# A change to a kernel

A Trainium2 kernel in raw Bass. Each change is traced through the code before it is run; then its result is given, and at the end why.

## The inputs

From the reference program:

~~~python
D_MODEL = 1024
BATCH = 1
SEQ = 1024
DEPTH = 1
DEC_BATCH = 1
DEC_SEQ = 32
PAST_LEN = 128
CHUNK = 64
D_MIX = D_MODEL
HEAD_DIM = 64
ATTN_WIDTH = D_MIX // 2
N_HEADS = ATTN_WIDTH // HEAD_DIM
N_KV_HEADS = 2
GQA_REP = N_HEADS // N_KV_HEADS
WINDOW = 128
WIN_CHUNKS = WINDOW // CHUNK
WIN_KEEP = WINDOW
ATTN_SCALE = HEAD_DIM ** -0.5
NEG_BIG = -1e30
GMLP_WIDTH = D_MIX - ATTN_WIDTH
GMLP_CHUNK = 128
GMLP_GROUPS = 4
GMLP_GROUP_DIM = GMLP_WIDTH // GMLP_GROUPS
Q_COLS = N_HEADS * HEAD_DIM
KV_COLS = N_KV_HEADS * HEAD_DIM
IN_COLS = Q_COLS + 2 * KV_COLS + 2 * GMLP_WIDTH
SPLITS = (Q_COLS, Q_COLS + KV_COLS, Q_COLS + 2 * KV_COLS, Q_COLS + 2 * KV_COLS + GMLP_WIDTH)
D_FF = -(-8 * D_MODEL // (3 * 256)) * 256
kernel_name = "hybrid_swa_sink_gmlp_streaming_step"
_drawn_inputs = setup_inputs
def setup_inputs(seed: int = 0) -> dict:
    key = jax.random.key(seed)
    ks = jax.random.split(key, 20)
    f32 = jnp.float32
    nrm = lambda k, shape, s: (jax.random.normal(k, shape, f32) * s)
    return {
        "x_prompt": nrm(ks[0], (BATCH, SEQ, D_MODEL), 1.0),
        "x_sample": nrm(ks[1], (DEC_BATCH, DEC_SEQ, D_MODEL), 1.0),
        "cache_attn_k": nrm(ks[2], (DEPTH, DEC_BATCH, WIN_KEEP, N_KV_HEADS, HEAD_DIM), 1.0),
        "cache_attn_v": nrm(ks[3], (DEPTH, DEC_BATCH, WIN_KEEP, N_KV_HEADS, HEAD_DIM), 1.0),
        "g_mix": 1.0 + nrm(ks[4], (DEPTH, D_MODEL), 0.05),
        "w_in": nrm(ks[5], (DEPTH, D_MODEL, IN_COLS), D_MODEL ** -0.5),
        "attn_sinks": nrm(ks[6], (DEPTH, N_HEADS), 0.5),
        "gmlp_ln_g": 1.0 + nrm(ks[7], (DEPTH, GMLP_WIDTH), 0.05),
        "gmlp_ln_b": nrm(ks[8], (DEPTH, GMLP_WIDTH), 0.02),
        "gmlp_w_spatial": nrm(ks[9], (DEPTH, GMLP_GROUPS, GMLP_CHUNK, GMLP_CHUNK), GMLP_CHUNK ** -0.5),
        "gmlp_b_spatial": 1.0 + nrm(ks[10], (DEPTH, GMLP_GROUPS, GMLP_CHUNK), 0.1),
        "w_out": nrm(ks[11], (DEPTH, D_MIX, D_MODEL), D_MIX ** -0.5),
        "g_ffn": 1.0 + nrm(ks[12], (DEPTH, D_MODEL), 0.05),
        "w_gate": nrm(ks[13], (DEPTH, D_MODEL, D_FF), D_MODEL ** -0.5),
        "w_up": nrm(ks[14], (DEPTH, D_MODEL, D_FF), D_MODEL ** -0.5),
        "w_down": nrm(ks[15], (DEPTH, D_FF, D_MODEL), D_FF ** -0.5),
        "g_final": 1.0 + nrm(ks[16], (D_MODEL,), 0.05),
    }
def setup_inputs(seed=0):
    import zlib
    import numpy as np
    out = dict(_drawn_inputs(seed))
    spreads = {}
    factors = {'attn_sinks': 8.0, 'gmlp_ln_b': 2.955}
    for name, (base, spread) in spreads.items():
        noise = np.random.default_rng([zlib.crc32(name.encode()), seed]).standard_normal(out[name].shape)
        drawn = base * np.exp(spread * noise) if base else spread * noise
        out[name] = __import__('jax').numpy.asarray(drawn.astype(out[name].dtype))
    for name, factor in factors.items():
        out[name] = (out[name] * factor).astype(out[name].dtype)
    return out
~~~

## The kernel

This version passes the check below. Parts that the changes do not touch are left out, as marked.

~~~python
from contextlib import ExitStack
import concourse.bass as bass
from concourse import mybir
F32 = mybir.dt.float32
F32R = mybir.dt.float32r
ALU = mybir.AluOpType
ACT = mybir.ActivationFunctionType
AX_X = mybir.AxisListType.X
P = 128
D = 1024
SEQ, DEC = 1024, 32
TOK = SEQ + DEC
ROWS = SEQ // P + 1
SAMPLE = ROWS - 1
# ... lines 15 to 17 left out
KT = D // P
# ... lines 19 to 33 left out
KH = KT // 2
# ... lines 35 to 53 left out
SAMPLE_RUN = -(-STEPS // 4)
SAMPLE_TURNS = {(0, 3): 2, (0, 5): 2, (1, 1): 2, (1, 2): 2, (1, 3): 2, (1, 4): 1,
                (3, 0): 2, (3, 2): 2, (3, 4): 2, (4, 0): 2, (4, 2): 2, (4, 3): 1}
EARLY_SLOTS, LATE_SLOTS = 4, 2
RAW_LOADS = {(1, 2): range(4, 6), (1, 5): range(6, 8), (2, 1): range(8, 10), (2, 3): range(10, 11),
             (3, 5): range(11, 13), (4, 1): range(13, 15), (4, 3): range(15, 17), (5, 0): range(17, 19),
             (5, 2): range(19, 21), (5, 4): range(21, 22)}
def raw_slot(r):
    return (r % EARLY_SLOTS, r // EARLY_SLOTS + 1) if r < CHUNKS else (
        EARLY_SLOTS + (r - CHUNKS) % LATE_SLOTS, (r - CHUNKS) // LATE_SLOTS + 1)
def raws_before(n, g):
    return sum(c for at, c in SAMPLE_TURNS.items() if at < (n, g))
PIECES = 4
LAST_ORDER = [0, 2, 4, 6, 8, 1, 3, 5, 7]
LAST_TILE = LAST_ORDER[-1]
PROJ = [("v", 0), ("g", 0), ("g", 1), ("g", 2), ("g", 3), ("u", 0), ("u", 1),
        ("k", 0), ("q", 0), ("q", 1), ("q", 2), ("q", 3), ("u", 2), ("u", 3)]
LATE_U = 12
PROJ_BLOCKS = [(0, 0), (1, 0), (0, 1), (1, 1), (0, 2), (1, 2)] + [
    (t, b) for t in range(2, len(PROJ)) for b in range(BLOCKS)]
N_PROJ = len(PROJ)
N_BLOCKS = len(PROJ_BLOCKS)
ATTN_BLOCK = PROJ_BLOCKS.index((PROJ.index(("q", 1)), 0))
def proj_bank(n):
    return n % 4 if n < ATTN_BLOCK else n % 2
def bank_blocks_before(n):
    return n - 3 if n < ATTN_BLOCK else n - 1
STAGE = 3
UNIT_WOUT = N_PROJ
UNIT_FFN = UNIT_WOUT + KT
UNITS = 5 * PAIRS
def last_block(t):
    return max(n for n, (tt, _) in enumerate(PROJ_BLOCKS) if tt == t) + 1
def make_schedule():
    s = [("front", 0), ("front", 1), ("back", 0), ("front", 2), ("split", 0), ("back", 1),
         ("front", 3), ("back", 2), ("split", 1), ("front", 4), ("back", 3), ("front", 5),
         ("block", 0, 0), ("back", 4), ("front", 6), ("block", 0, 1), ("back", 5), ("front", 7),
         ("evac", 0), ("block", 1, 0), ("back", 6), ("front", 8), ("block", 1, 1), ("back", 7),
         ("evac", 1), ("block", 2, 0), ("back", 8), ("block", 2, 1), ("evac", 2),
         ("block", 3, None), ("evac", 3), ("block", 4, None), ("evac", 4), ("split", 2),
# ... lines 94 to 100 stand in the diff
        if q1 <= t < q1 + PAIRS:
            first = 5 * (t - q1) + 2 * b
            s += [("block", n, 0), ("tick", first), ("block", n, 1), ("evac", n)]
            if b < 2:
                s.append(("tick", first + 1))
        elif n == N_BLOCKS - 3:
            s += [("block", n, 0), ("tick", UNITS), ("block", n, 1), ("evac", n), ("tick", UNITS + 1)]
        elif n == N_BLOCKS - 2:
            s += [("block", n, 0), ("tick", UNITS + 2), ("block", n, 1), ("evac", n), ("cat", 0), ("cat", 1)]
        else:
            s.append(("block", n, None))
            if n == 6:
                s.append(("consts",))
            for what, at in turn.items():
                if at == n:
                    s.append(("turn",) + what)
            s.append(("evac", n))
        for g in range(GROUPS):
            if n == 3 * g + 8:
                s.append(("affine", g))
            if n == 3 * g + 11:
                s.append(("mix", g))
        if b == BLOCKS - 1 and t + 2 < N_PROJ:
            s.append(("split", t + 2))
        if b == BLOCKS - 1 and t == LATE_U:
            s.append(("late",))
        if n in w_out_after:
            s.append(("split", UNIT_WOUT + w_out_after[n]))
    s += [("cat", 2), ("split", UNIT_WOUT + 7)]
    for i in range(3, ROWS):
        s.append(("cat", i))
    return s
SCHEDULE = make_schedule()
STAGED = [item[1] for item in SCHEDULE if item[0] == "split"]
PLACE = {unit: n for n, unit in enumerate(STAGED)}
def side_parts(item):
    kind = item[0]
    if kind == "consts":
        return ["tril", "cache"]
    if kind == "turn":
# ... lines 141 to 171 left out
def build(nc, a, o):
    x_rows = [a["x_prompt"][0, P * i:P * i + P, :] for i in range(SAMPLE)] + [a["x_sample"][0]]
    y_rows = [o["y_prompt"][0, P * i:P * i + P, :] for i in range(SAMPLE)] + [o["y_sample"][0]]
    with ExitStack() as ctx:
# ... lines 176 to 185 left out
        h_late = sb("h_late", [P, 2, KT, BLK_W[2]], F32R)
        h_first = sb("h_first", [P, 2, KT, BLK_W[0]], F32R)
        h_mid = sb("h_mid", [P, 2, KT, BLK_W[1]], F32R)
        h_blocks = [h_first, h_mid, h_late]
        wbuf_at = -(-nc.sbuf_base // 32) * 32
        wbuf = sb("wbuf", [P, KT * 2 * D], F32R)
        stage_at = -(-nc.sbuf_base // 32) * 32
        stage = sb("stage", [P, STAGE, D])
        gain = sb("gain", [P, D])
# ... lines 195 to 236 left out
        w_hl = wbuf[:, :].rearrange("p (s h c) -> p s h c", s=KT, h=2)
        def place(name, shape, at, dt=F32):
            return nc.alloc_sbuf_tensor_at(name, shape, dt, offset=at)
        sample_cat = place("sample_cat", [P, KT, 2, DEC], trans_at, F32R)
        xb = place("xb", [P, KH, P], trans_at + 2048)
        y_ring = [place("y_even", [P, D], work_at + 57344), place("y_odd", [P, D], trans_at + 4096)]
        xn_ffn = place("xn_ffn", [P, D], wsp_at)
        xa = place("xa", [P, KT, P], stage_at)
# ... lines 245 to 251 left out
        x_sample = place("x_sample", [P, KT, DEC], h_at + 63488)
        sample_gu = place("sample_gu", [DEC, 2, 2, P], h_at + 64512)
        sample_h = place("sample_h", [DEC, 2, P], h_at + 66560)
        w_stage = [place("w_stage_even", [P, 2, KT, P], wbuf_at), place("w_stage_odd", [P, 2, KT, P], wbuf_at + 16384)]
# ... lines 256 to 271 left out
        y_even = place("y_acc_even", [P, TILES, D], work_at + 40960)
        y_odd = place("y_acc_odd", [P, TILES, D], work_at)
        raw = [y_odd[:, x, :].rearrange("p (e c) -> p e c", e=2) for x in range(EARLY_SLOTS)]
        raw += [y_odd[:, 2 * x:2 * x + 2, 0:512] for x in range(LATE_SLOTS)]
        y_sample = place("y_acc_sample", [DEC, D], work_at + 57344)
        du = place("down_u", [P, TILES, 512], trans_at)
        resid = [place("resid_0", [P, D], wsp_at), place("resid_1", [P, D], stage_at + 8192)]
        y_scratch = nc.dram_tensor("y_scratch", [TOK, D], F32)
# ... lines 280 to 282 left out
        def y_row(i):
            return y_ring[i % 2][row_parts(OUT_ORDER[i]), :]
        def y_acc_row(i):
            return y_sample[:, :] if i == SAMPLE else [y_even, y_odd][i % 2][:, i // 2, :]
# ... lines 287 to 291 left out
        ps = ctx.enter_context(nc.psum_tensor("ps", [P, 8, 512], F32))
# ... lines 293 to 305 left out
        y_out = sem("y_out")
        last_squared = sem("last_squared")
        last_begun = sem("last_begun")
        last_scaled = sem("last_scaled")
# ... lines 310 to 350 left out
        y_added = sem("y_added")
# ... lines 352 to 410 left out
        tile_done = sem("tile_done")
        group_done = sem("group_done")
        u_copied = sem("u_copied")
        c11_ready = sem("c11_ready")
        u2_down = sem("u2_down")
        c12_begun = sem("c12_begun")
        c12_added = sem("c12_added")
        c21_begun = sem("c21_begun")
        c21_added = sem("c21_added")
        q_copied = sem("q_copied")
        q_summed = sem("q_summed")
        c22_u_added = sem("c22_u_added")
        sample_added = sem("sample_added")
        block = ctx.enter_context(nc.Block())
        def unit_landed(eng, n):
            eng.wait_ge(stage_landed[PLACE[n] % STAGE], 32 * (PLACE[n] // STAGE + 1))
        def unit_stage(n):
            return stage[:, PLACE[n] % STAGE, :]
        def unit_parts(n):
            if n < N_PROJ:
                return w_hl[:, 6 + n % 2, 0, :], w_hl[:, 6 + n % 2, 1, :]
            return w_hl[:, n - UNIT_WOUT, 0, :], w_hl[:, n - UNIT_WOUT, 1, :]
        def trans_user_before(t):
            users = [x for x in range(t) if PROJ[x][0] in "vgu" and x % 2 == t % 2]
            return users[-1] if users else None
        def turned_pair(r):
            b = 4 + 2 * (r % 2)
            return ps[:, b:b + 2, :].rearrange("p b (k t) -> p (b k) t", t=P)
        def unit_of(u):
            j, p = divmod(u, 5)
            return j, ([2 * p, 2 * p + 1] if p < 4 else [SAMPLE])
        def unit_shape(u):
            j, rows = unit_of(u)
            return (j, P, 2, P) if len(rows) == 2 else (j, DEC, 1, DEC + DH)
        def stat(tensor, u):
            j, n, tiles, keys = unit_shape(u)
            return tensor[0:n, u % 4, :].rearrange("p (h x) -> p h x", h=2)[:, :, 0:tiles]
        def prob(u):
            j, n, tiles, keys = unit_shape(u)
            return probs[0:n, u % 3, :, :].rearrange("p (h x) c -> p h x c", h=2)[:, :, 0:tiles, 0:keys]
        def score(u):
# ... lines 452 to 457 stand in the diff
        def tile_finished(eng, n, t):
            if t == TILES - 1:
                eng.wait_ge(group_done, groups_with(n, GROUPS_A_FORM - 1))
            else:
                eng.wait_ge(tile_done, (TILES - 1) * n + t + 1)
        @block.sync
        def _(sp):
            w_in = a["w_in"][0].rearrange("(k p) c -> p k c", p=P)
            w_out = a["w_out"][0]
            w_gate = a["w_gate"][0].rearrange("(k p) c -> p k c", p=P)
            w_up = a["w_up"][0].rearrange("(k p) c -> p k c", p=P)
            w_down = a["w_down"][0].rearrange("(f p) c -> p f c", p=P)
            act_rows = act_scratch.ap().rearrange("n p t -> p n t")
            act_pairs = act_scratch.ap().rearrange("(c x) p t -> p x c t", x=STAGES)
            t_rows = t_scratch.ap().rearrange("(x c) p t -> p c x t", x=4)
            t_pairs = t_scratch.ap().rearrange("(x c) p t -> p x c t", x=4)
            def columns(dst, landed, w, c0):
                dst = dst.rearrange("p (k c) -> p k c", k=KT)
                for h in range(2):
                    sp.dma_start(dst[:, 4 * h:4 * h + 4, :],
                                 w[:, 4 * h:4 * h + 4, bass.ds(c0, P)]).then_inc(landed, 16)
            def load_unit(n):
                if PLACE[n] >= STAGE:
                    sp.wait_ge(split_lo, PLACE[n] - STAGE + 1)
                dst, landed = unit_stage(n), stage_landed[PLACE[n] % STAGE]
                if n < N_PROJ:
                    kind, j = PROJ[n]
                    if kind == "q":
                        d3 = dst.rearrange("p (k c) -> p k c", k=KT)
                        for h in range(2):
                            c0 = Q0 + DH * (j + 4 * h)
                            sp.dma_start(d3[:, :, DH * h:DH * h + DH],
                                         w_in[:, :, c0:c0 + DH]).then_inc(landed, 16)
                    else:
                        c0 = {"k": K0, "v": V0, "u": U0, "g": G0}[kind] + P * j
                        columns(dst, landed, w_in, c0)
                else:
                    k = n - UNIT_WOUT
                    for h in range(2):
                        r0 = DH * (k + 4 * h) if k < PAIRS else P * k + DH * h
                        sp.dma_start(dst[DH * h:DH * h + DH, :], w_out[r0:r0 + DH, :]).then_inc(landed, 16)
# ... lines 499 to 553 left out
            def load_y(i):
# ... lines 555 to 557 left out
                sp.dma_start(y_row(i), x_rows[OUT_ORDER[i]]).then_inc(y_landed[i % 2], 16)
# ... lines 559 to 566 left out
            for i in range(ROWS):
# ... lines 568 to 572 left out
                sp.wait_ge(y_added, i + 1)
                sp.dma_start(y_scratch[row_tokens(OUT_ORDER[i]), :], y_row(i)).then_inc(y_spilled[i % 2], 16)
# ... lines 575 to 686 left out
            store_piece(CHUNKS - 1, 2)
            load_piece(CHUNKS - 1, 3)
            sp.wait_ge(hidden_out[0], 16 * CHUNKS)
            for k in range(2, GROUPS_A_FORM):
                load_w(k)
                load_x(k)
                if k == 2:
                    sp.wait_ge(sample_out, 16 * CHUNKS)
                    for x in range(4):
                        n = min(SAMPLE_RUN * P, D_FF - SAMPLE_RUN * P * x)
                        sp.dma_start(sample_rows[QUARTERS[x], 0:n],
                                     sample_scratch.ap()[:, SAMPLE_RUN * P * x:SAMPLE_RUN * P * x + n]
                                     ).then_inc(sample_landed, 16)
            store_piece(CHUNKS - 1, 3)
            for r in range(2):
                load_raw(r)
            store_step(CHUNKS - 1, 1)
            sp.wait_ge(hidden_out[1], 16 * CHUNKS)
            for k in (GROUPS_A_FORM, GROUPS_A_FORM + 1):
                load_w(k)
                load_x(k)
            for r in range(2, EARLY_SLOTS):
                load_raw(r)
            store_sums(CHUNKS - 1)
            for j in range(2):
                sp.wait_ge(act_sums_out[j], 16 * CHUNKS)
                sp.wait_ge(t_stored[j], 32 * CHUNKS)
            sp.dma_start(y_sample[:, :], y_scratch[row_tokens(SAMPLE), :]).then_inc(sample_back, 16)
            for n in range(1, STAGES):
                for g in range(2 if n == 1 else 0, GROUPS_A_FORM):
                    for r in RAW_LOADS.get((n, g), ()):
                        load_raw(r)
                    load_w(GROUPS_A_FORM * n + g)
                    load_x(GROUPS_A_FORM * n + g)
                if n in (2, 4, 5):
                    for k in ((0, 1) if n == 2 else (2, 3) if n == 4 else (4, 5)):
                        load_resid(k)
            load_resid(6)
            load_resid(7)
            for r in range(2 * ROWS, 3 * ROWS - 1):
# ... lines 727 to 734 stand in the diff
            sp.wait_ge(y_out, 16 * (ROWS + 1))
        @block.gpsimd
        def _(pool):
            nc.gpsimd.memset(ident[:, :], 0.0).then_inc(pool_consts, 1)
            nc.gpsimd.memset(neg_half[:, :], -0.5).then_inc(pool_consts, 1)
            nc.gpsimd.memset(neg_row[:, :], NEG_BIG).then_inc(pool_consts, 1)
            nc.gpsimd.memset(one_row[:, :], 1.0).then_inc(pool_consts, 1)
            nc.gpsimd.memset(ln_mv[:, :, :], 1.0).then_inc(pool_consts, 1)
            pool.wait_ge(pool_consts, 5)
            nc.gpsimd.affine_select(out=ident[:, :], in_=ident[:, :], compare_op=ALU.not_equal, fill=1.0,
                                    base=0, pattern=[[-1, P]], channel_multiplier=1).then_inc(pool_consts, 1)
            def root(r):
                rows = row_parts(tile_of(r))
                col = slice(r, r + 1)
                if r >= 1:
                    pool.wait_ge(rstd_ready, r)
                if r == ROWS:
                    pool.wait_ge(ln_rstd_ready, GROUPS)
                pool.wait_ge(sumsq_ready, r + 1)
                nc.gpsimd.tensor_scalar(meansq[rows, col], sumsq[rows, col], 1.0 / D, 1e-6,
                                        ALU.mult, ALU.add).then_inc(meansq_ready, 1)
                pool.wait_ge(meansq_ready, r + 1)
                nc.gpsimd.tensor_tensor(rstd[rows, col], meansq[rows, col], neg_half[rows, 0:1],
                                        ALU.pow).then_inc(rstd_ready, 1)
            for item in SCHEDULE:
                if item[0] == "front":
                    if item == ("front", 4):
                        pool.wait_ge(tril_ready, 1)
                    root(item[1])
                if item == ("back", 2):
                    pool.wait_ge(wsp_landed, 16)
                    pool.wait_ge(rstd_ready, 4)
                    nc.gpsimd.affine_select(out=wsp, in_=wsp, compare_op=ALU.is_ge, fill=0.0, base=0,
                                            pattern=[[0, GROUPS], [-1, P]],
                                            channel_multiplier=1).then_inc(tril_ready, 1)
                if item[0] == "turn" and item[1] == "g":
                    g = item[2]
                    pool.wait_ge(ln_aggr, ROWS * (g + 1))
                    if g == 0:
                        pool.wait_ge(rstd_ready, ROWS)
# ... lines 775 to 781 left out
            def weight_sums(c, q):
                gate, up = w_stage[q][:, 0, :, :], w_stage[q][:, 1, :, :]
                a11, a12, a21, a22 = gate[:, 0:KH, :], gate[:, KH:KT, :], up[:, 0:KH, :], up[:, KH:KT, :]
# ... lines 785 to 849 left out
            def resid_even(t):
# ... lines 851 to 853 left out
                nc.gpsimd.tensor_tensor(y_even[:, t, 512:D], r[:, 512:D], du[:, t, :], ALU.add).then_inc(c12_begun, 1)
# ... lines 855 to 857 left out
            def resid_odd(t):
# ... lines 859 to 864 left out
                nc.gpsimd.tensor_tensor(y_odd[:, t, 512:D], y_odd[:, t, 512:D], du[:, t, :],
                                        ALU.add).then_inc(c22_u_added, 1)
                pool.wait_ge(c22_u_added, t + 1)
                nc.gpsimd.tensor_tensor(y_odd[:, t, 512:D], y_odd[:, t, 512:D], r[:, 512:D],
# ... lines 869 to 881 left out
        def _(pe):
# ... lines 883 to 899 left out
            def norm_back(r):
# ... lines 901 to 915 left out
                for k in range(KT):
                    t = turn(out[:, k, 0:n], src[:, P * k:P * k + P], ident[rows, rows])
                t.then_inc(turned, 1)
            def proj_block(n, half):
# ... lines 920 to 929 left out
                for k in (range(KT) if half is None else range(4 * half, 4 * half + 4)):
                    w = [x[:, P * k:P * k + P] for x in (hi, lo)]
                    last = three_passes(ps[:, proj_bank(n), 0:width], w,
                                        (h_blocks[b][:, 0, k, :], h_blocks[b][:, 1, k, :]), k == 0, k == KT - 1)
# ... lines 934 to 1004 left out
            def turn_probs(u):
                j, rows = unit_of(u)
                pe.wait_ge(probs_ready, u + 1)
                if u >= 1:
                    pe.wait_ge(probs_t_ready, u)
                for x, i in enumerate(rows):
                    for h in range(2):
                        at = (2 * h + x) * P
                        if i == SAMPLE:
                            t = turn(ps[0:DEC + DH, 6, at:at + DEC], probs[0:DEC, u % 3, 2 * h, 0:DEC + DH],
                                     ident[0:DEC, 0:DEC])
                        else:
                            t = turn(ps[:, 6, at:at + P], probs[:, u % 3, 2 * h + x, :], ident[:, :])
                t.then_inc(probs_turned, 1)
            def probs_v(u):
                j, rows = unit_of(u)
                pe.wait_ge(probs_t_ready, u + 1)
                if u == 0:
                    pe.wait_ge(v_even_zero, 1)
                if u >= 1:
                    pe.wait_ge(attn_ready, u)
                for x, i in enumerate(rows):
                    for h in range(2):
                        hc = slice(DH * h, DH * h + DH)
                        if i == SAMPLE:
                            n = DEC + DH
                            last = mm(ps[hc, 7, 0:DEC], v_sample[0:n, hc], probs_t[0:n, u % 2, 2 * h, 0:DEC],
                                      start=True, stop=True)
                            continue
                        for half, v in enumerate((v_even, v_nat)):
                            at = P * x + DH * half
                            last = mm(ps[hc, 7, at:at + DH], v[:, i, hc],
                                      probs_t[:, u % 2, 2 * h + x, DH * half:DH * half + DH],
                                      start=True, stop=True)
                last.then_inc(pv_done, 1)
            def tick(t):
                if t < UNITS:
                    scores(t)
                if 0 <= t - 2 < UNITS:
                    turn_probs(t - 2)
                if 0 <= t - 3 < UNITS:
# ... lines 1046 to 1052 stand in the diff
                pe.wait_ge(cat_lo, i + 1)
                if i == SAMPLE:
                    pe.wait_ge(sample_ready, 1)
                for k in range(KT):
                    if r == 0:
                        pe.wait_ge(split_lo, PLACE[UNIT_WOUT + k] + 1)
# ... lines 1059 to 1065 stand in the diff
            for item in SCHEDULE:
                kind = item[0]
                if kind == "back":
                    norm_back(item[1])
                elif kind == "block":
                    proj_block(item[1], item[2])
                elif kind == "consts":
                    consts()
                elif kind == "turn":
                    turn_tile(item[1], item[2])
                elif kind == "mix":
                    mix(item[1])
                elif kind == "tick":
                    tick(item[1])
            for i in range(ROWS):
                out_proj(i)
                if i >= 1:
                    norm_back(ROWS + i - 1)
            def product(c, q, p, j=1):
                s = 2 * c + q
                bank = {P1: BANK_1, P2: BANK_1, P6: BANK_6, P5: BANK_A, P3: BANK_A, P7: BANK_B, P4: BANK_B
                        }[p][bank_set(s, q, j)]
                if first_step(s):
                    if p == P1:
                        pe.wait_ge(plain_lo, [4, 7][j])
                        if j == 0:
                            pe.wait_ge(t_12_lo, 2)
                            pe.wait_ge(t_34_lo, 2)
                            pe.wait_ge(y_added, ROWS - 1)
                        else:
                            pe.wait_ge(x_sample_ready, 1)
                    elif p == P6 and j == 1:
                        pe.wait_ge(t_12_lo, 4)
                    elif p == P5:
                        if j == 0:
                            pe.wait_ge(y_added, ROWS)
                        else:
                            pe.wait_ge(t_2_ready, 4)
                    elif p == P7 and j == 1:
                        pe.wait_ge(t_34_lo, 4)
                    elif p == P3 and j == 1:
# ... lines 1107 to 1132 left out
            def sample_pair(c):
# ... lines 1134 to 1138 left out
                for q in range(2):
                    for k in range(KT):
                        out = ps[QUARTERS[k % 4], BANK_6[0], 2 * P * q:2 * P * q + 2 * P].rearrange("p (h c) -> p h c", h=2)
                        t = mm(out, x_sample[:, k, :], w_stage[q][:, :, k, :], start=k < 4, stop=k >= KT - 4)
# ... lines 1143 to 1233 left out
        def _(act):
            def norm_front(r):
# ... lines 1236 to 1240 left out
                elif r < 2 * ROWS:
                    act.wait_ge(y_added, r - ROWS + 1)
                    src = y_row(r - ROWS)
                else:
# ... lines 1245 to 1254 left out
                    src = y_acc_row(i)
# ... lines 1256 to 1351 left out
            def plain_forms(v):
# ... lines 1353 to 1360 left out
                else:
                    nc.scalar.copy(xf[j][:, X_B22, 0, :, cols], src[:, KH:KT, :]).then_inc(plain_hi, 1)
# ... lines 1363 to 1386 left out
            def weight_hi(c, q, n):
# ... lines 1388 to 1390 left out
                if n in (W_A11, W_A12, W_A22):
                    act.wait_ge(w_landed[q], 64 * c + 64)
                    src = {W_A11: gate[:, 0:KH, :], W_A12: gate[:, KH:KT, :], W_A22: up[:, KH:KT, :]}[n]
# ... lines 1394 to 1532 left out
            def copy_out(n, t):
                dst, copied = {0: (du[:, t, :], u_copied), 1: (y_even[:, t, 0:512], c11_ready),
                               3: (y_odd[:, t, 512:D], q_copied)}[n]
# ... lines 1536 to 1541 left out
            def keep_sample_rows():
                act.wait_ge(sample_turned, 1)
                nc.scalar.copy(sample_in[:, 0:4, :, :].rearrange("p i c t -> p (i c t)"), ps[:, 0, :]
                               ).then_inc(sample_in_ready, 1)
                nc.scalar.copy(sample_in[:, 4:6, 0:3, :].rearrange("p i c t -> p i (c t)"),
                               ps[:, 1, 0:2 * P].rearrange("p (i t) -> p i t", i=2)[:, :, 0:3 * DEC]
                               ).then_inc(sample_in_ready, 1)
            last = STEPS - 1
            copy_p1(last, 1)
            copy_p57(last, 1)
            form_hi(0, 0)
            silu_c11(last, 1)
            form_hi(0, 1)
            form_hi(0, 2)
            silu_c12(last, 1)
            form_hi(0, 3)
            form_hi(0, 4)
            form_hi(0, 5)
            keep_sample_rows()
            for n in range(STAGES - 1):
                ahead = 2 if n == 0 else GROUPS_A_FORM
                for g in range(ahead):
                    form_hi(n + 1, g)
                if n in (0, 1, 3):
                    for t in range(TILES):
                        copy_out(n, t)
                for g in range(ahead, GROUPS_A_FORM):
                    form_hi(n + 1, g)
            for i in range(ROWS - 1):
                norm_front(2 * ROWS + i)
            def last_squares(h):
                act.wait_ge(sumsq_ready, 3 * ROWS - 2)
                if h == 1:
                    act.wait_ge(resid_used, 2 * TILES)
                else:
                    act.wait_ge(c21_added, TILES)
                nc.scalar.activation(ps[:, 2 + h, :], y_acc_row(LAST_TILE)[:, 512 * h:512 * h + 512], ACT.Square,
                                     accum_out=last_sq[:, h:h + 1]).then_inc(last_squared, 1)
            last_squares(1)
            last_squares(0)
            act.wait_ge(last_begun, 2)
# ... lines 1583 to 1588 stand in the diff
                return nc.vector.tensor_tensor(out, x, hi.bitcast(F32), ALU.subtract)
            nc.vector.memset(v_even[DH:P, 0, :], 0.0).then_inc(v_even_zero, 1)
            def sinks():
                dve.wait_ge(sink_landed, 16)
                by_pair = sink8[:, :].rearrange("p (h j) -> p j h", h=2)
                for x in range(2):
                    nc.vector.tensor_copy(sink[:, :, :, x], by_pair).then_inc(sinks_ready, 1)
                    nc.vector.tensor_scalar(nsink[:, :, :, x], by_pair, -1.0, None, ALU.mult).then_inc(sinks_ready, 1)
            def norm_front(r):
                i = tile_of(r)
                rows = row_parts(i)
                src = xin[rows, i % 4, :] if r < ROWS else y_row(r - ROWS) if r < 2 * ROWS else y_acc_row(i)
                if r % ROWS == 0:
                    dve.wait_ge(gain_landed, 16 * (r // ROWS + 1))
                dve.wait_ge(rstd_ready, r + 1)
                dst = xn[rows, i % 2, :] if r < ROWS else xn_ffn[rows, :] if r < 2 * ROWS else src
                nc.vector.scalar_tensor_tensor(out=dst, in0=src, scalar=rstd[rows, r:r + 1],
                                               in1=gain[rows, :], op0=ALU.mult,
                                               op1=ALU.mult).then_inc(xn_ready, 1)
            def norm_back(r):
                i = r % ROWS
                n = P if i != SAMPLE else DEC
                dve.wait_ge(hi_ready, r + 1)
                h = h_tile(i)
                low(h[:, 1, :, :], turned_pair(r)[:, :, 0:n], h[:, 0, :, :]).then_inc(lo_ready, 1)
            def split(n):
                dve.wait_ge(split_hi, PLACE[n] + 1)
                hi, lo = unit_parts(n)
                low(lo, unit_stage(n), hi).then_inc(split_lo, 1)
            def side(item):
                m = SIDE[item]
                dve.wait_ge(side_done, m + 1)
                return ps[:, 4 + m % 4, :]
            def consts():
                src = side(("consts", "tril"))
                nc.vector.tensor_copy(wsp_t[:, :, :], src.rearrange("p (g s) -> p g s", g=GROUPS)).then_inc(side_freed, 1)
                src = side(("consts", "cache"))
                nc.vector.tensor_copy(kc_t, src[:, 0:DH]).then_inc(side_freed, 1)
            def turn_tile(kind, g):
                if kind == "k":
                    src = side(("turn", "k", 0, 0))
# ... lines 1630 to 1718 left out
                dve.wait_ge(denom_ready, u + 1)
                nc.vector.reciprocal(stat(rden, u), stat(denom, u)).then_inc(rden_ready, 1)
                dve.wait_ge(rden_ready, u + 1)
                nc.vector.tensor_tensor(prob(u), prob(u),
                                        stat(rden, u).unsqueeze(3).to_broadcast([n, 2, tiles, keys]),
                                        ALU.mult).then_inc(probs_ready, 1)
            def probs_out(u):
                j, n, tiles, keys = unit_shape(u)
                dve.wait_ge(probs_turned, u + 1)
                src = ps[0:keys, 6, :].rearrange("p (h x c) -> p h x c", h=2, c=P)[:, :, 0:tiles, 0:n]
                dst = probs_t[0:keys, u % 2, :, :].rearrange("p (h x) c -> p h x c", h=2)[:, :, 0:tiles, 0:n]
                nc.vector.tensor_copy(dst, src).then_inc(probs_t_ready, 1)
            def attn_out(u):
                j, rows = unit_of(u)
                dve.wait_ge(pv_done, u + 1)
                t0, t1 = row_tokens(rows[0]).start, row_tokens(rows[-1]).stop
                nc.vector.tensor_copy(cat[:, j, t0:t1], ps[:, 7, 0:t1 - t0]).then_inc(attn_ready, 1)
            def tick(t):
                if t == 0:
                    sinks()
                if t < UNITS:
                    maxima(t)
                if 0 <= t - 1 < UNITS:
                    normalise(t - 1)
                if 0 <= t - 2 < UNITS:
                    probs_out(t - 2)
                if 0 <= t - 3 < UNITS:
                    attn_out(t - 3)
            def split_cat(i):
                dve.wait_ge(cat_hi, i + 1)
                h = h_tile(i)
                low(h[:, 1, :, :], cat[:, :, row_tokens(i)], h[:, 0, :, :]).then_inc(cat_lo, 1)
            def banks(rows, b):
                return ps[rows, b:b + 2, :].rearrange("p b c -> p (b c)")
            def add_banks(i, b, y, added):
                nc.vector.tensor_tensor(y, banks(row_parts(i), b), y, ALU.add).then_inc(added, 1)
            def sample_low(b, y, n):
                nc.vector.tensor_tensor(y, banks(slice(DEC, 2 * DEC), b), y, ALU.add).then_inc(low_added, 1)
                dve.wait_ge(low_added, n)
            def add_out_proj(r):
                i = OUT_ORDER[r]
# ... lines 1760 to 1767 stand in the diff
                    norm_front(item[1])
                elif kind == "back":
                    norm_back(item[1])
                elif kind == "split":
                    split(item[1])
                elif kind == "consts":
                    consts()
                elif kind == "turn":
                    turn_tile(item[1], item[2])
                elif kind == "affine":
                    affine(item[1])
                elif kind == "mix":
                    mix(item[1])
                elif kind == "evac":
                    evacuated(item[1])
                elif kind == "late":
                    late()
                elif kind == "tick":
                    tick(item[1])
                elif kind == "cat":
                    split_cat(item[1])
            def turned_tile(i):
                return turned_pair(ROWS + OUT_ORDER.index(i))
            def even_low(v):
                j, cols = form_columns(v)
                dve.wait_ge(plain_hi, v + 1)
                dve.wait_ge(xa_ready, v // 2 + 1)
                low(xf[j][:, X_B11:X_B21 + 1, 1, :, cols],
                    turned_tile(v).rearrange("p (s k) t -> p s k t", k=KH),
                    xf[j][:, X_B11:X_B21 + 1, 0, :, cols]).then_inc(plain_lo, 1)
            def t_34_of(p):
                return t_34_last if p == 3 else t_34
            def odd_blocks(v):
                p = v // 2
                j, cols = form_columns(v)
                b22 = turned_tile(v)[:, KH:KT, :]
                dve.wait_ge(plain_hi, v + 1)
                dve.wait_ge(xb_ready, p + 1)
                if p >= 1:
                    dve.wait_ge(t_12_lo, p)
# ... lines 1808 to 1817 left out
            def fourth_sum(p):
                dve.wait_ge(t_2_ready, p + 1)
                dve.wait_ge(t_3_ready, p + 1)
                nc.vector.tensor_tensor(t_34_of(p)[:, 1, :, :], xa[:, KH:KT, :], t_12[:, 1, :, :],
# ... lines 1822 to 1832 left out
            def weight_lo(c, q, n):
                s = 2 * c + q
                gate, up = w_stage[q][:, 0, :, :], w_stage[q][:, 1, :, :]
                src = {W_A11: gate[:, 0:KH, :], W_A12: gate[:, KH:KT, :], W_A22: up[:, KH:KT, :],
# ... lines 1837 to 1955 left out
                pairs, x = GROUP_PAIRS[k % GROUPS_A_FORM], x_dn[k % RING]
                dve.wait_ge(x_dn_hi, k + 1)
                low(x[:, 1, 0:pairs, :], xd_in[k % STAGED_FORMS][:, 0:pairs, :], x[:, 0, 0:pairs, :]).then_inc(x_dn_lo, 1)
            def form_lo(n, g):
                down_weight_lo(GROUPS_A_FORM * n + g)
                act_lo(GROUPS_A_FORM * n + g)
            def add_tile(n, t):
                a, b = ps[:, DOWN_A[t], :], ps[:, DOWN_B[t], :]
                tile_finished(dve, n, t)
                if n == 2:
                    dve.wait_ge(u_copied, t + 1)
                    nc.vector.tensor_tensor(du[:, t, :], b, du[:, t, :], ALU.add).then_inc(u2_down, 1)
                elif n == 4:
                    dve.wait_ge(c12_begun, t + 1)
                    y = y_even[:, t, 512:D]
                    nc.vector.tensor_tensor(y, a, y, ALU.add).then_inc(c12_added, 1)
                elif n == 5:
                    dve.wait_ge(q_copied, t + 1)
                    y = y_odd[:, t, 512:D]
                    nc.vector.tensor_tensor(y, b, y, ALU.add).then_inc(q_summed, 1)
                elif n == 6:
                    dve.wait_ge(c21_begun, t + 1)
                    y = y_odd[:, t, 0:512]
                    nc.vector.tensor_tensor(y, b, y, ALU.add).then_inc(c21_added, 1)
            def add_sample(h):
                y = y_sample[:, 512 * h:512 * h + 512]
                dve.wait_ge(raw_used, CHUNKS * (h + 1))
                if h == 0:
                    dve.wait_ge(sample_back, 16)
                for x in range(3):
                    nc.vector.tensor_tensor(y, ps[QUARTERS[x], SAMPLE_BANK, :], y, ALU.add).then_inc(low_added, 1)
                    dve.wait_ge(low_added, 3 * h + x + 2)
                nc.vector.tensor_tensor(y, ps[QUARTERS[3], SAMPLE_BANK, :], y, ALU.add).then_inc(sample_added, 1)
            last = STEPS - 1
            second_u(last, 1)
            p5_p7(last, 1)
            for g in range(3):
                form_lo(0, g)
            blocks(last, 1)
            hidden(last, 1)
            for g in range(3, GROUPS_A_FORM):
# ... lines 1997 to 2005 stand in the diff
            add_tile(STAGES - 1, 0)
            for i in range(2):
                norm_front(2 * ROWS + i)
            add_tile(STAGES - 1, 1)
            for i in range(2, 4):
                norm_front(2 * ROWS + i)
            add_tile(STAGES - 1, 2)
            for i in range(4, ROWS - 1):
                norm_front(2 * ROWS + i)
            y, r = y_acc_row(LAST_TILE), 3 * ROWS - 1
            dve.wait_ge(last_squared, 1)
            nc.vector.tensor_scalar(last_mean[:, :], last_sq[:, 1:2], 1.0 / D, 1e-6,
                                    ALU.mult, ALU.add).then_inc(last_begun, 1)
            nc.vector.tensor_tensor(y[:, 512:D], y[:, 512:D], gain[:, 512:D], ALU.mult).then_inc(last_begun, 1)
            add_tile(STAGES - 1, TILES - 1)
            dve.wait_ge(meansq_ready, r)
            dve.wait_ge(last_begun, 2)
            dve.wait_ge(last_squared, 2)
            nc.vector.scalar_tensor_tensor(out=meansq[:, r:r + 1], in0=last_sq[:, 0:1], scalar=1.0 / D,
                                           in1=last_mean[:, :], op0=ALU.mult, op1=ALU.add).then_inc(meansq_ready, 1)
            dve.wait_ge(rstd_ready, r + 1)
            nc.vector.scalar_tensor_tensor(out=y[:, 0:512], in0=y[:, 0:512], scalar=rstd[:, r:r + 1],
                                           in1=gain[:, 0:512], op0=ALU.mult, op1=ALU.mult).then_inc(xn_ready, 1)
_OUTS = [("y_prompt", (1, SEQ, D)), ("y_sample", (1, DEC, D)),
         ("state_attn_k_prompt", (1, 1, P, 2, DH)), ("state_attn_v_prompt", (1, 1, P, 2, DH)),
         ("state_attn_k_sample", (1, 1, P, 2, DH)), ("state_attn_v_sample", (1, 1, P, 2, DH)),
         ("state_gmlp_v_sample", (1, 1, DEC, GROUPS * P))]
def kernel(**inputs):
    import numpy as _np
    import concourse.bacc as _bacc
    from concourse.bass_utils import run_bass_kernel_spmd as _run
    nc = _bacc.Bacc("TRN2", target_bir_lowering=False, num_devices=1, dynamic_dma_scratch_size=1024)
    arrays, ins, outs = {}, {}, {}
    for name, value in inputs.items():
        arr = _np.ascontiguousarray(value)
        arrays[f"in_{name}"] = arr
        ins[name] = nc.dram_tensor(f"in_{name}", arr.shape, mybir.dt.from_np(arr.dtype), kind="ExternalInput").ap()
    for name, shape in _OUTS:
        outs[name] = nc.dram_tensor(f"out_{name}", shape, F32, kind="ExternalOutput").ap()
    build(nc, ins, outs)
    r = _run(nc, [arrays], core_ids=[0])
    return tuple(r.results[0][f"out_{name}"] for name, _ in _OUTS)
~~~

## The check

Each version is built for the chip and then run in the instruction-level simulator with its race detector on. The run must end, and the outputs must be finite and agree with the reference within bounds. A version can fail by a data race, a semaphore race, a deadlock, NaN or inf, wrong values, a read of memory that it has not written, or a refusal by the build. The simulator fills memory that was never written with NaN and refuses most reads of bytes that still belong to an earlier tile. The race detector takes semaphore waits and drains, with what follows from them, as order. Queue order serves between TensorE's matmuls and transposes, except in the row-tile case below; on another engine it does not order a compute instruction's write after an earlier compute instruction's read, whatever the distance. It also counts as data races, when nothing orders them, two engines on one PSUM bank and 32-partition quadrant, reads included; two matmuls from different row tiles of one tiling mode into one bank and quadrant; and two Pool instructions in which different Q7 cores both read or both write the same 16 partitions, the cores being counted from each operand's start partition. A wait on an engine's compute instruction covers its earlier compute instructions. Most reads of SBUF or PSUM bytes last written under another tensor's name are refused, padding included.

## Change 1, to the kernel above

~~~diff
--- before.py
+++ after.py
@@ -94,7 +94,7 @@
          ("block", 5, None), ("evac", 5), ("split", 3)]
     turn = {("v", 0): 6, ("k", 0): 25}
     turn.update({("g", g): 3 * g + 7 for g in range(GROUPS)})
-    w_out_after = {16: 0, 19: 1, 22: 2, 25: 3, 28: 4, 31: 5, 38: 6}
+    w_out_after = {16: 0, 19: 1, 22: 2, 25: 3, 28: 4, 31: 5, 39: 6}
     q1 = PROJ.index(("q", 1))
     for n in range(6, N_BLOCKS):
         t, b = PROJ_BLOCKS[n]
@@ -452,6 +452,8 @@
             j, n, tiles, keys = unit_shape(u)
             b = 2 + 2 * (u % 2)
             return ps[0:n, b:b + 2, 0:2 * P].rearrange("p h (x c) -> p h x c", c=P)[:, :, 0:tiles, 0:keys]
+        def out_banks(r):
+            return 2 * ((r + 1) % 2)
         def squares(r):
             b = 2 + 2 * (r % 2)
             return ps[row_parts(tile_of(r)), b:b + 2, :].rearrange("p b c -> p (b c)")
@@ -727,8 +729,6 @@
                 i = tile_of(r)
                 sp.wait_ge(xn_ready, r + 1)
                 sp.dma_start(y_rows[i], y_acc_row(i)).then_inc(y_out, 16)
-            sp.wait_ge(last_scaled, 1)
-            sp.dma_start(y_rows[LAST_TILE][:, 512:D], y_acc_row(LAST_TILE)[:, 512:D]).then_inc(y_out, 16)
             sp.wait_ge(xn_ready, 3 * ROWS)
             sp.dma_start(y_rows[LAST_TILE][:, 0:512], y_acc_row(LAST_TILE)[:, 0:512]).then_inc(y_out, 16)
             sp.wait_ge(states_out, 32)
@@ -1046,7 +1046,7 @@
                     probs_v(t - 3)
             def out_proj(r):
                 i = OUT_ORDER[r]
-                if r == 0:
+                if r == 1:
                     pe.wait_ge(proj_evac, N_BLOCKS)
                 if r >= 2:
                     pe.wait_ge(y_added, r - 1)
@@ -1059,7 +1059,7 @@
                     x = h_tile(i)
                     last = row_products(i, (x[:, 0, k, :], x[:, 1, k, :]),
                                         sample_cat[:, k, :, :].rearrange("p h t -> p (h t)"), w_hl[:, k, :, :],
-                                        2 * (r % 2), k == 0, k == KT - 1)
+                                        out_banks(r), k == 0, k == KT - 1)
                     if r == ROWS - 1 and k < KT - 1:
                         last.then_inc(wout_unit_done, 1)
                 last.then_inc(wout_done, 1)
@@ -1583,6 +1583,8 @@
             act.wait_ge(rstd_ready, 3 * ROWS)
             y = y_acc_row(LAST_TILE)[:, 512:D]
             nc.scalar.activation(y, y, ACT.Copy, scale=rstd[:, 3 * ROWS - 1:3 * ROWS]).then_inc(last_scaled, 1)
+            act.wait_ge(last_scaled, 1)
+            act.dma_start(y_rows[LAST_TILE][:, 512:D], y).then_inc(y_out, 16)
         @block.vector
         def _(dve):
             def low(out, x, hi):
@@ -1760,8 +1762,8 @@
                 dve.wait_ge(wout_done, r + 1)
                 dve.wait_ge(y_landed[r % 2], 16 * (r // 2 + 1))
                 if i == SAMPLE:
-                    sample_low(2 * (r % 2), y_row(r), 1)
-                add_banks(i, 2 * (r % 2), y_row(r), y_added)
+                    sample_low(out_banks(r), y_row(r), 1)
+                add_banks(i, out_banks(r), y_row(r), y_added)
             for item in SCHEDULE:
                 kind = item[0]
                 if kind == "front":
@@ -1997,9 +1999,9 @@
                 form_lo(0, g)
             for n in range(STAGES - 1):
                 for g in range(GROUPS_A_FORM):
+                    form_lo(n + 1, g)
                     if n in (1, 4) and g == GROUPS_A_FORM - 1:
                         add_sample(n // 4)
-                    form_lo(n + 1, g)
                 if n in (2, 4, 5):
                     for t in range(TILES):
                         add_tile(n, t)
~~~

### Trace

**Step 1. The hunks.**
- `w_out_after`: the `split` of unit `UNIT_WOUT + 6` moves from block 38 to block 39. It touches `w_hl[:, 6]`, `stage`, `split_hi` and `split_lo`.
- `out_banks(r)` is new: banks 2, 3 for even r and banks 0, 1 for odd r. The old start was `2 * (r % 2)`.
- Sync loses the wait on `last_scaled` and the store of columns 512 to D of the last tile.
- `out_proj`: the wait `proj_evac >= N_BLOCKS` moves from r = 0 to r = 1, and the products go to `out_banks(r)`.
- ACT gains a wait on `last_scaled` and that store, on `y_out`.
- `add_out_proj` reads `out_banks(r)`, in `sample_low` too.
- In the DVE down loop, `form_lo(n + 1, g)` now precedes `add_sample`.

**Step 2. The moved split.** `PROJ` has 14 tiles and BLOCKS is 3, so `N_BLOCKS` is 42. Blocks 36 to 38 are tile 12 and 39 to 41 are tile 13. Does the order of splits change? Unit `UNIT_WOUT + 5` is split at 31, tile 13 after block 35, `UNIT_WOUT + 6` now after block 39, and `UNIT_WOUT + 7` at the end. No other split lies between 38 and 39, so `STAGED` and `PLACE` keep every value, and so do the stage slots.

`w_hl[:, 6]` is also the buffer of even projection tiles, the last being tile 12, which ends at block 38. The split comes one block later than before, so that reuse gets more room. Could it stall the load of the last unit? `load_unit` waits `split_lo >= PLACE[n] - STAGE + 1`; for place 21 that is 19, met by place 18, which precedes the moved one. No cycle is added.

**Step 3. The first output product, r = 0, in banks 2 and 3.** Who held them last? `proj_bank(n)` gives n % 2 from block 27 on, so late projections are in banks 0 and 1. Scores use `b = 2 + 2 * (u % 2)`; UNITS is 20, so the last user of banks 2, 3 is u = 18. PE has passed `turn_probs(18)`, whose line is `pe.wait_ge(probs_ready, u + 1)`; `probs_ready` follows `denom_ready`, hence the reads of that score. So r = 0 has no need of the `proj_evac` wait for its banks. At r = 1 banks 0 and 1 are taken, and `pe.wait_ge(proj_evac, N_BLOCKS)` stands there. The start of the loop is sound.

**Step 4. The alternation in steady state.** Producer and consumer agree: PE writes `out_banks(r)` and DVE adds `out_banks(r)`. Reuse of a pair by r + 2 is held by `pe.wait_ge(y_added, r - 1)`: r = 2 waits for 1, so row 0 has been added out of banks 2, 3. Between PE and DVE the swap is consistent.

**Step 5. A third user of banks 2 and 3.** `squares(r)` is `ps[..., b:b + 2, :]` with `b = 2 + 2 * (r % 2)`, keyed by `tile_of(r)`, and the hunk leaves it alone. It is the PSUM destination of the row squares. ACT `norm_front` for `r < 2 * ROWS` waits `y_added >= r - ROWS + 1` and takes `src = y_row(r - ROWS)`. The activation line itself is left out.

With ROWS = 9:
- r = 9 (row 0): odd, banks 4, 5, after `y_added >= 1`.
- r = 10 (row 1): even, banks 2, 3, after `y_added >= 2`.
- r = 12 (row 3): banks 2, 3, after `y_added >= 4`.
- r = 16 (row 7): banks 2, 3, after `y_added >= 8`.

So the squares of odd rows go to banks 2, 3. Formerly odd rows' own products lay in 2, 3, the add had emptied them, and the concurrent product of the next even row was in 0, 1. Now the next even row's product is in 2, 3.

**Step 6. Is there an order between squares of row 1 and product of row 2?** PE issues `out_proj(0)`, `out_proj(1)`, `norm_back(9)`, `out_proj(2)`, `norm_back(10)`. Before `out_proj(2)` the printed waits are `y_added >= 1`, `cat_lo` and whatever `norm_back(9)` needs, which concerns the squares of r = 9. The squares of r = 10 are needed only by `norm_back(10)`, which follows `out_proj(2)` in the queue. So PE can be in `out_proj(2)` while ACT, released by `y_added >= 2`, writes banks 2, 3.

From the other side, `y_added >= 2` says rows 0 and 1 were added; it says nothing of row 2's product. `y_added >= 3`, which would cover it, is not what r = 10 waits for. Neither direction has an edge in the printed lines.

The same happens for rows 3 and 4, 5 and 6, 7 and 8. For the last, `out_proj(8)` waits `y_added >= 7`, and squares r = 16 wait for 8. The Trainium skill's PSUM page says a TensorE write and a ScalarE write of one bank and quadrant at once raise an error and lose data; the check counts it as a data race. The squares can also overwrite a partial product, but the unordered access is met first.

**Step 7. The hand-over to the gate product.** In `product`, the first P1 with j = 0 waits `y_added >= ROWS - 1`, that is 8, and P5 waits 9. The last product, r = 8, formerly sat in 0, 1 and now sits in 2, 3. `BANK_1` and `BANK_A` are left out, so whether P1 takes the pair that row 8 now holds is open. Their differing waits look cut to the old parity, a second possible conflict.

**Step 8. The final store from ACT.** ACT scales columns 512 to D, increments `last_scaled`, then waits for it on its own queue before `act.dma_start`; the DMA therefore starts after the write is complete. ACT may issue DMAs. Counts on `y_out`: 8 rows by sync, one half by sync, one half by ACT, ten in all, and `sp.wait_ge(y_out, 16 * (ROWS + 1))` asks for 160. It is a final total with no intermediate wait printed. This closes.

**Step 9. The moved `add_sample`.** `RAW_LOADS` names g = 5, so the last group is 5. At n = 1 DVE now forms group (2, 5) first and then waits `raw_used >= CHUNKS`. `SAMPLE_TURNS` ends the first half at (1, 4) and starts the second at (3, 0). Forming (2, 5) needs PE no further than stage 2, before any second-half use of the sample bank. The second `add_sample`, after (5, 5), follows turns ending at (4, 3). No cycle shows, though the ring waits are unseen.

**Step 10. Forecast.** The deciding place is the parity of `out_banks` against the unchanged `squares`: ACT squares of row 1 in banks 2, 3 against PE's `out_proj(2)` in the same banks, unordered, repeated for every later odd row. The P1 hand-over is a weaker second. The remaining doubt is the unprinted use of `squares(r)` in ACT's `norm_front`. A PSUM bank conflict is expected to be reported.

Verdict before the run: it fails with a data race (chance of passing: 8 in 100).

### Result

The version failed with a data race.

~~~text
PsumBankConflict: PSUM bank conflict (core 0): DVE READ(ps) and the earlier PE WRITE(ps) both use PSUM bank 2, partitions 0-31, and nothing orders them: the earlier instruction is PE instruction #2070 and engine DVE is only synchronized with PE instructions through #2056.
Prior Instruction I-3611 :  PE Matmult out=[dt.float32@ps_set+1024:[[4096, 128], [1, 256]]] in=[dt.float32r@x_forms_58_set+8448:[[36480, 128], [1, 256]], dt.float32r@w_forms_65_set+640:[[7168, 128], [1, 128]]] start_tensor_calc=False stop_tensor_calc=False tile_size=(128, 128) tile_position=(0, 0) 
Current Instruction I-7451 : DVE TensorTensor wait:S[y_landed0]>=80 out=[dt.float32@y_even_51_set:[[1024, 128], [1, 1024]]] in=[dt.float32@ps_set+1024:[[4096, 128], [1, 1024]], dt.float32@y_even_51_set:[[1024, 128], [1, 1024]]] op=AluOpType.add  update:S[y_added]++1
~~~

## Trying a fix

Step 7 holds. DVE's wait `y_landed0` >= 80 marks r = 8, adding from `out_banks(8)`, banks 2 and 3; PE #2070, very likely first-step P1, wrote bank 2, after `y_added` >= 8. P1 must wait for `ROWS`; P5's wait already suffices. No message names step 5's `squares`.

~~~diff
--- before.py
+++ after.py
@@ -1092,5 +1092,5 @@
                             pe.wait_ge(t_12_lo, 2)
                             pe.wait_ge(t_34_lo, 2)
-                            pe.wait_ge(y_added, ROWS - 1)
+                            pe.wait_ge(y_added, ROWS)
                         else:
                             pe.wait_ge(x_sample_ready, 1)
~~~

With `y_added` >= 9, PE starts the gate products only after DVE has read row 8 out of banks 2 and 3. The increment needs `wout_done` >= 9, issued earlier on PE, so no cycle shows; left-out DVE lines before `add_out_proj(8)` could still hide one. The squares of step 5 remain the other doubt, though their conflict would likely have been reported earlier. The later moves, ACT's store and `add_sample`, look sound. Chance of passing: 87 in 100.

The patched version passed the check.

The run confirms that waiting for `ROWS` suffices in the simulator; the patched version was not run on a chip. The patch cures the fault and keeps the swap, giving up only P1's start beside the last add. That P1 made the blamed write remains a guess, since `BANK_1` is left out. P5's own wait for `ROWS` is now likely redundant.

## Why change 1 failed

Two engines on one PSUM bank and quadrant need an order, by the check and the Trainium skill's PSUM page. That page reports an error and wrong reads on trn2, so a chip is exposed too; the new product can also overwrite row 8's sum (not run). Before the change row 7 lay in banks 2 and 3, so a count of 8 freed them; row 8 was in the other pair.

The trace in hindsight. The outcome was reached mainly by another cause. Step 7 found the real one but left `BANK_1` open as unprinted. Step 10 is false in calling the `squares` parity "The deciding place" and in "The P1 hand-over is a weaker second". Step 5's "It is the PSUM destination of the row squares" rested on a left-out activation line. The patched version keeps the swap and the `squares` lines and passes, so the conflict that steps 5 and 6 expected does not arise in the simulator; likely `norm_front` does not write there for those rows. The counts in steps 2, 3, 8 and 9 recompute correctly, and the patched version keeps all their hunks, which settles them for the simulator only.

To carry over. When a change swaps the bank parity of a loop, recheck each later user of those banks whose wait leaves out any trip: such a count, here `ROWS - 1` against `ROWS`, rests on which pair the trips left out hold.
